# A change to a kernel

A Trainium2 kernel in Tile for eight cores. Each change is traced through the code before it is run; then its result is given, and at the end why.

## The inputs

From the reference program:

~~~python
D_MODEL = 1024
BATCH = 1
SEQ = 2048
DEPTH = 1
MIX_WIDTH = D_MODEL
ATT_WIDTH = MIX_WIDTH // 2
POOL_WIDTH = MIX_WIDTH - ATT_WIDTH
HEAD_DIM = 64
N_Q_HEADS = ATT_WIDTH // HEAD_DIM
N_KV_HEADS = 2
Q_PER_KV = N_Q_HEADS // N_KV_HEADS
KV_WIDTH = N_KV_HEADS * HEAD_DIM
Q_BLOCK = 128
GRID_W = 64
AXIS_ROPE_DIM = HEAD_DIM // 2
ROPE_THETA = 10000.0
POOL_WINDOWS = (2, 4, 8, 16)
N_POOL_GROUPS = len(POOL_WINDOWS)
POOL_GROUP_DIM = POOL_WIDTH // N_POOL_GROUPS
IN_PROJ_WIDTH = ATT_WIDTH + 2 * KV_WIDTH + POOL_WIDTH
D_FF = 2816
CONV_W = 3
N_MOD = 6
EPS = 1e-6
kernel_name = "hybrid_gqa_pool_convffn_adaln_block"
_drawn_inputs = setup_float32
def setup_float32(seed: int = 0) -> dict:
    key = jax.random.key(0)
    ks = jax.random.split(key, 16)
    f32 = jnp.float32
    nrm = lambda k, shape, s: jax.random.normal(k, shape, f32) * s
    return {
        "x": nrm(ks[0], (BATCH, SEQ, D_MODEL), 1.0),
        "c": nrm(ks[1], (BATCH, D_MODEL), 1.0),
        "w_ada": nrm(ks[2], (DEPTH, D_MODEL, N_MOD * D_MODEL), 0.5 * D_MODEL ** -0.5),
        "b_ada": nrm(ks[3], (DEPTH, N_MOD * D_MODEL), 0.01),
        "norm1_g": 1.0 + nrm(ks[4], (DEPTH, D_MODEL), 0.02),
        "w_in": nrm(ks[5], (DEPTH, D_MODEL, IN_PROJ_WIDTH), D_MODEL ** -0.5),
        "q_norm_g": 1.0 + nrm(ks[6], (DEPTH, HEAD_DIM), 0.02),
        "k_norm_g": 1.0 + nrm(ks[7], (DEPTH, HEAD_DIM), 0.02),
        "w_pool": nrm(ks[8], (DEPTH, N_POOL_GROUPS, POOL_GROUP_DIM, POOL_GROUP_DIM), POOL_GROUP_DIM ** -0.5),
        "pool_scale": 1.0 + nrm(ks[9], (DEPTH, POOL_WIDTH), 0.1),
        "w_out": nrm(ks[10], (DEPTH, MIX_WIDTH, D_MODEL), MIX_WIDTH ** -0.5),
        "norm2_g": 1.0 + nrm(ks[11], (DEPTH, D_MODEL), 0.02),
        "w_up": nrm(ks[12], (DEPTH, D_MODEL, 2 * D_FF), D_MODEL ** -0.5),
        "conv_w": nrm(ks[13], (DEPTH, CONV_W, 2 * D_FF), CONV_W ** -0.5),
        "conv_b": nrm(ks[14], (DEPTH, 2 * D_FF), 0.01),
        "w_down": nrm(ks[15], (DEPTH, D_FF, D_MODEL), D_FF ** -0.5),
    }
def setup_float32(seed=0):
    import zlib
    import numpy as np
    out = dict(_drawn_inputs(seed))
    spreads = {}
    factors = {'b_ada': 5.252,
     'norm1_g': 8.0,
     'q_norm_g': 8.0,
     'k_norm_g': 8.0,
     'pool_scale': 2.97,
     'norm2_g': 8.0,
     'conv_b': 34.441}
    for name, (base, spread) in spreads.items():
        noise = np.random.default_rng([zlib.crc32(name.encode()), seed]).standard_normal(out[name].shape)
        drawn = base * np.exp(spread * noise) if base else spread * noise
        out[name] = __import__('jax').numpy.asarray(drawn.astype(out[name].dtype))
    for name, factor in factors.items():
        out[name] = (out[name] * factor).astype(out[name].dtype)
    return out
def setup_inputs():
    return {k: jnp.asarray(v).astype(jnp.bfloat16) for k, v in setup_float32(0).items()}
~~~

## The kernel

This version passes the check below. Parts that the changes do not touch are left out, as marked.

~~~python
import numpy as np
import concourse.bass as bass
from concourse import mybir
from concourse.libnrt import PhysicalAddress, get_dma_mask_from_physical, logical_to_physical_core_id
F32 = mybir.dt.float32
BF = mybir.dt.bfloat16
FH = mybir.dt.float16
ACT = mybir.ActivationFunctionType
ALU = mybir.AluOpType
AX = mybir.AxisListType
NC = 8
T = 2048
D = 1024
TL = T // NC
KC = D // 128
DFF = 2816
MF = DFF // 128
EPS = 1e-6
GRP = [list(range(NC))]
WINS = (2, 4, 8, 16)
MA = 16
WARM = 18
MSC = 128.0
MSC2 = float(np.array([MSC, MSC], np.float16).view(np.float32)[0])
def input_shard_spec():
    sh = ("core_a", "core_b", "hbm")
    return {"c": (None, sh), "w_ada": (None, sh, None)}
ORDER = list(range(0, 64)) + list(range(192, 256)) + list(range(64, 192))
def _table():
# ... lines 30 to 32 left out
    inv = (1.0 / (np.float32(10000.0) ** (np.arange(0, 32, 2, dtype=np.float32) / np.float32(32)))).astype(np.float32)
    ar, ac = row[:, None] * inv[None], col[:, None] * inv[None]
    cr, sr, cc, sc = np.cos(ar), np.sin(ar), np.cos(ac), np.sin(ac)
    rope = np.concatenate([cr, cr, cc, cc, -sr, sr, -sc, sc], axis=1).astype(np.float32)
    order = np.array(ORDER)
    tab = np.zeros((NC, 128, 384), np.float32)
# ... lines 39 to 57 left out
def kernel(tc, ins, outs):
# ... lines 59 to 62 left out
    band_d = nc.inline_tensor(bands, name="const_band")
    bandh_d = nc.inline_tensor(bands_h, name="const_band_h")
    sync_dep = mybir.DependencyInfo(mybir.DependencyClass.Sync, mybir.DependencyReason.DATA)
    def after(inst, prev):
        tc.add_manual_dep(inst.ins, prev.ins.name, sync_dep, reason="order of loads")
        return inst
    with (
        tc.sbuf_pool(name="c", bufs=1) as cp,
        tc.sbuf_pool(name="xw", bufs=1, reuse_waits="tile") as xp,
        tc.sbuf_pool(name="uw", bufs=1, reuse_waits="tile") as up_,
    ):
        pid = nc.sync.partition_id()
# ... lines 75 to 79 left out
        ep = ep_cm.__enter__()
        def banks(tag, n, bufs):
            return lambda name=tag, dt=F32: pp.tile([128, n * (512 if dt == F32 else 1024)], dt, name=name, tag=tag, bufs=bufs)
        psA, psB, psV, psT = banks("a", 2, 2), banks("b", 1, 2), banks("v", 1, 1), banks("t", 1, 1)
        mk = ep.tile([128, TL], FH, name="mk")
        mva = ep.tile([128, 2, 2, 65], BF, name="mva")
        KA = xp.tile([128, NC, 2, TL], FH, name="KA", offset=32768)
        VA = ep.tile([128, NC, 260], BF, name="VA")
        qA = [ep.tile([128, 4, 2, 128], FH, name=f"qA{t}") for t in range(2)]
        zt = [ep.tile([128, 128], FH, name=f"z{i}") for i in range(2)]
        hx = cp.tile([128, 10, 16], BF, name="hx")
        mhalf = cp.tile([128, 8], F32, name="mhalf")
        def constants():
            nc.vector.memset(mhalf[:], -0.5)
            nc.vector.memset(mva[:], 1.0)
            for t in range(2):
                nc.vector.memset(qA[t][64:128, :, 0, :], 0.0)
                nc.vector.memset(qA[t][0:64, :, 1, :], 0.0)
                nc.vector.memset(zt[t][:], 0.0)
                nc.vector.memset(hx[:, 9 * t, :], 0.0)
        x = ins["x"]
        one = cp.tile([128, 1], F32, name="one")
        nc.vector.memset(one[:], 1.0)
        warm = cp.tile([128, 1], F32, name="warm")
        nc.scalar.activation(warm[:], one[:], ACT.Exp)
        constants()
        c_sb = cp.tile([128, 1], BF, name="c_sb")
        nc.sync.dma_start(out=c_sb[:], in_=ins["c"][:, :].rearrange("o p -> p o"))
        wa = xp.tile([128, 6 * D], BF, name="wa", offset=0)
        nc.sync.dma_start(out=wa[:, 0 : 2 * D], in_=ins["w_ada"][0, :, 0 : 2 * D])
        xt = [cp.tile([128, D], BF, name=f"xt{i}") for i in range(2)]
        xh = cp.tile([16, D], BF, name="xh")
        tab = cp.tile([128, 384], F32, name="tab")
        base = nc.sync.snap(pid * TL)
        nc.sync.dma_start(out=xt[0][0:64, :], in_=x[0, bass.ds(base, 64), :])
        nc.sync.dma_start(out=xt[0][64:128, :], in_=x[0, bass.ds(base + 192, 64), :])
        nc.sync.dma_start(out=xt[1][:, :], in_=x[0, bass.ds(base + 64, 128), :])
        nc.scalar.dma_start(out=tab[:], in_=tab_d[bass.ds(nc.scalar.snap(pid_a * 128), 128), :])
        hl = nc.scalar.snap((pid_a * TL + (T - 8)) % T)
        hr = nc.scalar.snap((pid_a * TL + TL) % T)
        nc.scalar.dma_start(out=xh[0:8, :], in_=x[0, bass.ds(hl, 8), :])
        nc.scalar.dma_start(out=xh[8:16, :], in_=x[0, bass.ds(hr, 8), :])
        idf = tab[:, 0:128]
        rope = tab[:, 128:384].rearrange("p (t c) -> p t c", t=2)
        r1 = cp.tile([68, 128], BF, name="r1")
        r2 = cp.tile([128, 128], BF, name="r2")
        r3 = cp.tile([48, 128], BF, name="r3")
        gqk = cp.tile([128, 2, 64], BF, name="gqk")
        cwr = ins["conv_w"][0].flatten().rearrange("(a b) -> a b", b=128)
        rows = lambda a: a.rearrange("(a b) -> a b", b=128)
        nc.gpsimd.dma_start(out=r1[0:48, :], in_=rows(ins["b_ada"][0, :]))
        nc.gpsimd.dma_start(out=r1[48:56, :], in_=rows(ins["norm1_g"][0, :]))
        nc.gpsimd.dma_start(out=r1[56:64, :], in_=rows(ins["norm2_g"][0, :]))
        nc.gpsimd.dma_start(out=r1[64:68, :], in_=rows(ins["pool_scale"][0, :]))
        nc.gpsimd.dma_start(out=gqk[:, 1, :], in_=ins["k_norm_g"][0:1, :].to_broadcast([128, 64]))
        nc.gpsimd.dma_start(out=gqk[:, 0, :], in_=ins["q_norm_g"][0:1, :].to_broadcast([128, 64]))
        wi = xp.tile([128, KC, 1280], BF, name="wi", offset=12288)
        wiv = ins["w_in"][0].rearrange("(k p) n -> p k n", p=128)
        nc.sync.dma_start(out=wi[:, :, 512:768], in_=wiv[:, :, 512:768])
        ce = cp.tile([128, 1], F32, name="ce")
        nc.scalar.activation(ce[:], c_sb[:], ACT.Exp, scale=-1.0)
        nc.vector.tensor_scalar(ce[:], ce[:], 1e38, 1.0, ALU.min, ALU.add)
        cr = cp.tile([128, 1], F32, name="cr")
        nc.vector.reciprocal(cr[:], ce[:])
        ca = cp.tile([128, 1], FH, name="ca")
        nc.vector.tensor_mul(ca[:], c_sb[:], cr[:])
        nc.vector.memset(KA[64:128, :, 0, :].bitcast(F32), MSC2)
        nc.vector.memset(KA[0:64, :, 1, :].bitcast(F32), MSC2)
        idh = cp.tile([128, 128], FH, name="idh")
        nc.vector.tensor_copy(idh[:], idf)
        idb = cp.tile([128, 128], BF, name="idb")
        nc.vector.tensor_copy(idb[:], idf)
        sel = cp.tile([8, 8, 128], FH, name="sel")
        nc.gpsimd.tensor_copy(sel[:], idf[0:8, 0:8].unsqueeze(2).to_broadcast([8, 8, 128]))
        mods = cp.tile([128, 48], F32, name="mods")
        ptl = cp.tile([128, 48], F32, name="ptl")
        pta = [cp.tile([128, NC, 16], F32, name="pta0"), cp.tile([128, NC, 32], F32, name="pta1")]
        def ada_mm(i):
            lo, hi = ((0, 16), (16, 48))[i]
            ps = psV("ada")
            for t in range(lo, hi):
                nc.tensor.matmul(ps[:, t : t + 1], lhsT=wa[:, t * 128 : (t + 1) * 128], rhs=ca[:], start=True, stop=True)
            (nc.vector.tensor_copy if i == 0 else nc.scalar.copy)(ptl[:, lo:hi], ps[:, lo:hi])
        def ada_ag(i):
            lo, hi = ((0, 16), (16, 48))[i]
            with tc.collective(replica_groups=GRP, shared_outs=[pta[i][:]], sems=1) as cc:
                inc = cc.remote_dma_broadcast_einops(pta[i][:], ptl[:, lo:hi], remote_sem=cc.sems[0], repeat="R p f -> S p R f")
                trig = cc.last_trigger
                cc.wait_inc(cc.sems[0], inc, acquire=[pta[i][:]])
            return trig
        def ada_sum(i):
            lo, hi = ((0, 16), (16, 48))[i]
            nc.vector.tensor_reduce(mods[:, lo:hi], pta[i][:].rearrange("p r t -> p t r"), AX.X, ALU.add)
            nc.vector.tensor_add(mods[:, lo:hi], mods[:, lo:hi], cols[:, lo:hi])
        cols = cp.tile([128, 68], F32, name="cols")
        cwc = cp.tile([128, 176], F32, name="cwc")
        pst = psT("rt", BF)
        nc.tensor.transpose(pst[:, 0:68], r1[:, :], idb[0:68, 0:68])
        nc.vector.tensor_copy(cols[:], pst[:, 0:68])
        ada_mm(0)
        wps = psA("warm")
        for i in range(WARM):
            nc.tensor.matmul(wps[:, 0:256], lhsT=wa[:, 0:128], rhs=wa[:, 0:256], start=True, stop=True)
        trig = ada_ag(0)
        ada_sum(0)
        for o in (0, 256):
            after(nc.sync.dma_start(out=wi[:, :, o : o + 256], in_=wiv[:, :, o : o + 256]), trig)
        after(nc.sync.dma_start(out=wa[:, 2 * D : 6 * D], in_=ins["w_ada"][0, :, 2 * D : 6 * D]), trig)
        for o in (768, 1024):
            after(nc.sync.dma_start(out=wi[:, :, o : o + 256], in_=wiv[:, :, o : o + 256]), trig)
        band = up_.tile([128, 2, 4, TL], FH, name="band", offset=57344)
        bandh = up_.tile([16, 4, TL], FH, name="bandh", offset=61440)
        after(nc.sync.dma_start(out=band[:], in_=band_d[bass.ds(nc.sync.snap(pid * 128), 128), :].rearrange("p (t g q) -> p t g q", t=2, g=4)), trig)
        after(nc.sync.dma_start(out=bandh[:], in_=bandh_d[bass.ds(nc.sync.snap(pid * 16), 16), :].rearrange("p (g q) -> p g q", g=4)), trig)
        wpl = cp.tile([128, 4, 128], BF, name="wpl")
        after(nc.sync.dma_start(out=wpl[:], in_=ins["w_pool"][0].rearrange("g c d -> c g d")), trig)
        n1, n2 = cols[:, 48:56], cols[:, 56:64]
        psc, cvb = cols[:, 64:68], cwc[:, 132:176]
        a1 = cp.tile([128, 8], F32, name="a1")
        nc.vector.scalar_tensor_tensor(a1[:], mods[:, 8:16], 1.0, n1, ALU.add, ALU.mult)
        b1 = mods[:, 0:8]
        if True:
            def rstd_of(ms, name, w=1, parts=128):
                r = ep.tile([128, w], F32, name=name)
                nc.vector.tensor_scalar(r[0:parts], ms, EPS, None, ALU.add)
                nc.gpsimd.tensor_tensor(r[0:parts], r[0:parts], mhalf[0:parts, 0:w], ALU.pow)
                return r
            hT = up_.tile([128, KC, 272], FH, name="hT", offset=49152)
            psx = [psB(f"xT{i}", FH)[:].rearrange("p (k c) -> p k c", k=4) for i in range(2)]
            psh = psV("xTh", FH)
            xn0 = None
            for i, (xx, p) in enumerate(((xt[0], 128), (xt[1], 128), (xh, 16))):
                ms = ep.tile([128, 1], F32, name=f"ms{i}")
                sq = ep.tile([128, D], BF, name="sq", bufs=1, tag="sq")
                nc.scalar.activation(sq[0:p], xx[0:p, :], ACT.Square, scale=1.0 / 32, accum_out=ms[0:p])
                r = rstd_of(ms[0:p], f"n1_{i}", 1, p)
                xn = ep.tile([128, D], FH, name="xn", bufs=2 if i < 2 else 1, tag="xn" if i < 2 else "xnh")
                nc.vector.tensor_scalar(xn[0:p], xx[0:p, :], r[0:p], None, ALU.mult)
                xn0 = xn if i == 0 else xn0
                for k in range(KC):
                    o = psx[k // 4][:, k % 4, i * 128 : (i + 1) * 128] if i < 2 else psh[:, k * 128 : k * 128 + p]
                    nc.tensor.transpose(o, xn[0:p, k * 128 : (k + 1) * 128], idh[0:p, 0:p])
            hraw = ep.tile([128, KC, 16], F32, name="hraw")
            nc.vector.tensor_copy(hraw[:], psh[:].rearrange("p (k c) -> p k c", k=KC)[:, :, 0:16])
            wps = psA("warm")
            for i in range(12):
                nc.tensor.matmul(wps[:, 0:256], lhsT=idh[:], rhs=xn0[:, 0:256], start=True, stop=True)
            rg = cp.tile([128, 2, 2, 2, 64], F32, name="rg")
            gf = cp.tile([128, 2, 64], F32, name="gf")
            nc.gpsimd.tensor_copy(gf[:, 1, :], gqk[:, 1, :])
            nc.gpsimd.tensor_scalar(gf[:, 0, :], gqk[:, 0, :], 0.125, 0.0, ALU.mult, ALU.add)
            for z in (1, 0):
                for t in range(2):
                    nc.gpsimd.tensor_mul(rg[:, t, z, 0, :], rope[:, t, 0:64], gf[:, z, :])
                    sv = rope[:, t, 64:128].rearrange("p (a b i) -> p a b i", a=2, b=2)
                    gv = gf[:, z, :].rearrange("p (a b i) -> p a b i", a=2, b=2)
                    ov = rg[:, t, z, 1, :].rearrange("p (a b i) -> p a b i", a=2, b=2)
                    for b in range(2):
                        nc.gpsimd.tensor_mul(ov[:, :, b, :], sv[:, :, b, :], gv[:, :, 1 - b, :])
            def rope_of(ps, nh, t, z, t1, t2, eng=nc.vector):
                pv = ps.rearrange("p (h d) -> p h d", d=64)
                t1v = t1.rearrange("p (h d) -> p h d", d=64)
                eng.tensor_mul(t1v, pv, rg[:, t, z, 0, :].unsqueeze(1).to_broadcast([128, nh, 64]))
                p5 = ps.rearrange("p (h a b i) -> p h a b i", a=2, b=2, i=16)
                o5 = t2.rearrange("p (h a b i) -> p h a b i", a=2, b=2, i=16)
                s5 = rg[:, t, z, 1, :].rearrange("p (a b i) -> p a b i", a=2, b=2)
                for b in range(2):
                    eng.tensor_mul(
                        o5[:, :, :, b, :], p5[:, :, :, 1 - b, :],
                        s5[:, :, b, :].unsqueeze(1).to_broadcast([128, nh, 2, 16]),
                    )
                eng.tensor_add(t1, t1, t2)
            def mean_sq(ps, nh, name):
                sq = ep.tile([128, 512], F32, name="rsq", bufs=1, tag="rsq")
                nc.scalar.activation(sq[:, 0 : nh * 64], ps, ACT.Square, scale=0.125)
                ss = ep.tile([128, nh], F32, name=name)
                nc.vector.tensor_reduce(ss[:], sq[:, 0 : nh * 64].rearrange("p (h d) -> p h d", d=64), AX.X, ALU.add)
                return rstd_of(ss[:], name + "r", nh)
            qp = [ep.tile([128, 512], FH, name=f"qp{t}") for t in range(2)]
            kr = ep.tile([128, 2, 128], FH, name="kr")
            kt1 = ep.tile([128, 2, 128], F32, name="kt1")
            kt2 = ep.tile([128, 2, 128], F32, name="kt2")
            ksq = ep.tile([128, 2, 128], F32, name="ksq")
            kss = ep.tile([128, 4], F32, name="kss")
            def q_mm(t, ps, ks):
                for k in ks:
                    nc.tensor.matmul(ps, lhsT=hT[:, k, t * 128 : (t + 1) * 128], rhs=wi[:, k, 0:512], start=k == 0, stop=k == KC - 1)
            def q_rope(t, ps):
                r = mean_sq(ps, 8, f"q{t}")
                t1 = ep.tile([128, 512], F32, name="rt1", bufs=1, tag="rt1")
                t2 = ep.tile([128, 512], F32, name="rt2", bufs=1, tag="rt2")
                rope_of(ps, 8, t, 0, t1[:], t2[:])
                nc.vector.tensor_mul(
                    qp[t][:].rearrange("p (j g d) -> p j g d", g=2, d=64), t1[:].rearrange("p (g j d) -> p j g d", g=2, d=64),
                    r[:].rearrange("p (g j) -> p j g", g=2).unsqueeze(3).to_broadcast([128, 4, 2, 64]),
                )
            def q_rope_pool(t, ps):
                q = ep.tile([128, 512], F32, name="q_sb")
                nc.scalar.copy(q[:], ps)
                r = mean_sq(q[:], 8, f"q{t}")
                t1 = ep.tile([128, 512], F32, name="rt1", bufs=1, tag="rt1")
                t2 = ep.tile([128, 512], F32, name="rt2", bufs=1, tag="rt2")
                rope_of(q[:], 8, t, 0, t1[:], t2[:], nc.gpsimd)
                nc.gpsimd.tensor_mul(
                    qp[t][:].rearrange("p (j g d) -> p j g d", g=2, d=64), t1[:].rearrange("p (g j d) -> p j g d", g=2, d=64),
                    r[:].rearrange("p (g j) -> p j g", g=2).unsqueeze(3).to_broadcast([128, 4, 2, 64]),
                )
            def q_T(t):
                pt = psT("qT", FH)
                for j in range(4):
                    nc.tensor.transpose(pt[:, j * 128 : (j + 1) * 128], qp[t][:, j * 128 : (j + 1) * 128], idh[:])
                ptv = pt[:, 0:512].rearrange("p (j c) -> p j c", j=4)
                nc.vector.tensor_copy(qA[t][0:64, :, 0, :], ptv[0:64])
                nc.vector.tensor_copy(qA[t][64:128, :, 1, :], ptv[64:128])
            ut = [up_.tile([128, 512], FH, name=f"ut{i}", offset=53504 + i * 1024) for i in range(3)]
            pooled = up_.tile([128, 4, TL], BF, name="pooled", offset=63488)
            cat = ep.tile([128, 2, KC, 128], BF, name="cat")
            catT = [cat[:, t] for t in range(2)]
            def pool_in(t, ps, ks):
                p, c0 = (128, t * 128) if t < 2 else (16, 256)
                for k in ks:
                    nc.tensor.matmul(ps[0:p, 0:512], lhsT=hT[:, k, c0 : c0 + p], rhs=wi[:, k, 768:1280], start=k == 0, stop=k == KC - 1)
                if ks[-1] == KC - 1:
                    nc.scalar.copy(ut[t][0:p, :], ps[0:p, 0:512])
            def pool_sums(h):
                ps = (psV, psT)[h]("sums", F32)
                for i in range(2):
                    g = 2 * h + i
                    for t in range(3):
                        p = 128 if t < 2 else 16
                        rhs = band[:, t, g, :] if t < 2 else bandh[:, g, :]
                        nc.tensor.matmul(ps[:, i * 256 : (i + 1) * 256], lhsT=ut[t][0:p, g * 128 : (g + 1) * 128], rhs=rhs, start=t == 0, stop=t == 2)
                nc.scalar.copy(pooled[:, 2 * h : 2 * h + 2, :], ps[:].rearrange("p (g q) -> p g q", g=2))
            def pool_mix(h):
                ps = (psV, psT)[h]("pmix", F32)
                for i in range(2):
                    g = 2 * h + i
                    nc.tensor.matmul(ps[:, i * 256 : (i + 1) * 256], lhsT=wpl[:, g, :], rhs=pooled[:, g, :], start=True, stop=True)
                for i in range(2):
                    g = 2 * h + i
                    nc.scalar.mul(cat[:, :, 4 + g, :], ps[:, i * 256 : (i + 1) * 256].rearrange("p (t q) -> p t q", t=2), psc[:, g : g + 1])
            ht = ep.tile([128, KC, 16], F32, name="ht")
            def halo_h():
                nc.vector.tensor_mul(ht[:], hraw[:], a1[:].unsqueeze(2).to_broadcast([128, KC, 16]))
                nc.vector.tensor_add(hT[:, :, 256:272], ht[:], b1.unsqueeze(2).to_broadcast([128, KC, 16]))
            ORDERED = {mybir.EngineType.PE, mybir.EngineType.Activation, mybir.EngineType.DVE}
            ms_cm = tc.manual_schedule(engines=ORDERED)
            ms_cm.__enter__()
            for k in range(4):
                nc.vector.tensor_scalar(hT[:, k, 0:256], psx[0][:, k, :], a1[:, k : k + 1], b1[:, k : k + 1], ALU.mult, ALU.add)
                nc.scalar.activation(hT[:, k + 4, 0:256], psx[1][:, k, :], ACT.Identity, scale=a1[:, k + 4 : k + 5], bias=b1[:, k + 4 : k + 5])
            kvp = [psV("kv0"), psT("kv1")]
            for i, k in enumerate((0, 4, 1, 5, 2, 6, 3, 7)):
                for t in range(2):
                    nc.tensor.matmul(kvp[t][:, 0:256], lhsT=hT[:, k, t * 128 : (t + 1) * 128], rhs=wi[:, k, 512:768], start=i == 0, stop=i == KC - 1)
            q0 = psA("q0")[:, 0:512]
            q1 = psA("q1")[:, 0:512]
            q_mm(0, q0, range(8))
            halo_h()
            for t in range(2):
                nc.scalar.activation(ksq[:, t, :], kvp[t][:, 0:128], ACT.Square, scale=0.125)
            nc.vector.tensor_reduce(kss[:], ksq[:].rearrange("p t (h d) -> p (t h) d", d=64), AX.X, ALU.add)
            krs = rstd_of(kss[:], "kss_r", 4)
            for t in range(2):
                rope_of(kvp[t][:, 0:128], 2, t, 1, kt1[:, t, :], kt2[:, t, :])
            for t in range(2):
                nc.scalar.copy(mva[:, t, :, 0:64], kvp[t][:, 128:256].rearrange("p (g d) -> p g d", g=2))
            nc.vector.tensor_mul(
                kr[:].rearrange("p t (h d) -> p (t h) d", d=64), kt1[:].rearrange("p t (h d) -> p (t h) d", d=64),
                krs[:].unsqueeze(2).to_broadcast([128, 4, 64]),
            )
            q_mm(1, q1, range(2))
            pt = psT("kT", FH)
            for t in range(2):
                nc.tensor.transpose(pt[:, t * 128 : (t + 1) * 128], kr[:, t, :], idh[:])
            nc.scalar.copy(mk[:], pt[:, 0:256])
            cc_cm = tc.collective(replica_groups=GRP, shared_outs=[KA[:], VA[:], pta[1][:]], sems=3)
            cc = cc_cm.__enter__()
            i1 = cc.remote_dma_broadcast_einops(KA[0:64, :, 0, :], mk[0:64, :], remote_sem=cc.sems[0], repeat="R p f -> S p R f")
            i1 += cc.remote_dma_broadcast_einops(KA[64:128, :, 1, :], mk[64:128, :], remote_sem=cc.sems[0], repeat="R p f -> S p R f")
            i2 = cc.remote_dma_broadcast_einops(VA[:], mva[:].rearrange("p t g d -> p (t g d)"), remote_sem=cc.sems[1], repeat="R p f -> S p R f")
            q_mm(1, q1, range(2, 8))
            q_rope(0, q0)
            ada_mm(1)
            i3 = cc.remote_dma_broadcast_einops(pta[1][:], ptl[:, 16:48], remote_sem=cc.sems[2], repeat="R p f -> S p R f")
            trig = cc.last_trigger
            q_rope_pool(1, q1)
            u0, u1 = psB("u0"), psB("u1")
            pool_in(0, u0, range(5))
            q_T(0)
            pool_in(0, u0, range(5, 8))
            pool_in(1, u1, range(8))
            cc.wait_inc(cc.sems[0], i1, acquire=[KA[:]])
            cc.wait_inc(cc.sems[1], i2, acquire=[VA[:]])
            cc.wait_inc(cc.sems[2], i3, acquire=[pta[1][:]])
            cc_cm.__exit__(None, None, None)
            chain = [trig] * 3
            def load(o, i):
                d = after(nc.sync.dma_start(out=o, in_=i), chain[-3])
                chain.append(d)
            att = [ep.tile([128, 8, 64], BF, name=f"att{t}") for t in range(2)]
            units = [(t, j) for t in range(2) for j in range(4)]
            mxs = {}
            def scores(c):
                u, ch = divmod(c, 4)
                t, j = units[u]
                if ch == 0:
                    mxs[u] = ep.tile([128, 4, 2], F32, name="mx", bufs=2, tag="mx")
                ps = psA("s")[:].rearrange("p (g n) -> p g n", g=2)
                for g in range(2):
                    p = slice(64 * g, 64 * g + 64)
                    nc.tensor.matmul(ps[:, 1 - g, :], lhsT=qA[t][p, j, g, :], rhs=KA[p, 2 * ch : 2 * ch + 2, g, :], start=True, stop=True)
                nc.vector.tensor_reduce(mxs[u][:, ch, :], ps, AX.X, ALU.max)
            def row_max(u):
                m2 = ep.tile([128, 2], F32, name="m2", bufs=2, tag="m2")
                nc.vector.tensor_reduce(m2[:], mxs[u][:].rearrange("p c g -> p g c"), AX.X, ALU.max)
                nc.vector.tensor_scalar(zt[u % 2][:].rearrange("p (a b) -> p a b", a=2)[:, :, 0], m2[:], -1.0 / MSC, None, ALU.mult)
            def max_rows(u):
                t, j = units[u]
                pz = psT("zT", FH)
                nc.tensor.transpose(pz[:, 0:128], zt[u % 2][:], idh[:])
                nc.scalar.copy(qA[t][64:128, j, 0, :], pz[64:128, 0:128])
                nc.scalar.copy(qA[t][0:64, j, 1, :], pz[0:64, 0:128])
            def probs(u, kp):
# ... lines 404 to 411 left out
                pe = ep.tile([128, 512], BF, name="pe", tag="pe", bufs=7)
                nc.scalar.activation(pe[:], st[:], ACT.Exp)
                return pe
            def values(kp, pe, pv):
                for i in range(4):
                    kk, g = i // 2, i % 2
                    nc.tensor.matmul(
                        pv[:, g * 65 : g * 65 + 65], lhsT=pe[:, i * 128 : (i + 1) * 128],
                        rhs=VA[:, kp, kk * 130 + g * 65 : kk * 130 + g * 65 + 65],
                        start=kp == 0 and i == 0, stop=kp == 7 and i >= 2, skip_group_check=True,
                    )
            def normalise(u, pv):
                t, j = units[u]
                pvv = pv[:, 0:130].rearrange("p (g d) -> p g d", g=2)
                rs = ep.tile([128, 2], F32, name="rs", bufs=2, tag="rs")
                nc.vector.reciprocal(rs[:], pvv[:, :, 64])
                nc.vector.tensor_mul(
                    att[t][:].rearrange("p (g j) d -> p g j d", g=2)[:, :, j, :], pvv[:, :, 0:64],
                    rs[:].unsqueeze(2).to_broadcast([128, 2, 64]),
                )
            def conv_cols():
                pc = psT("ct", BF)
                nc.tensor.transpose(pc[:, 0:128], r2[:, :], idb[:])
                nc.tensor.transpose(pc[:, 128:176], r3[:, :], idb[0:48, 0:48])
                nc.scalar.copy(cwc[:], pc[:, 0:176])
            a2 = ep.tile([128, 8], F32, name="a2")
            b2 = mods[:, 24:32]
            gb = [ep.tile([128, D], FH, name="g1bc"), cp.tile([128, D], FH, name="g2bc")]
            g1b, g2b = gb
            gc = [ep.tile([128, 8], FH, name=f"gc{i}") for i in range(2)]
            gr = ep.tile([8, 2, 128], FH, name="gr")
            def gates():
                nc.vector.scalar_tensor_tensor(a2[:], mods[:, 32:40], 1.0, n2, ALU.add, ALU.mult)
                for i, o in ((0, 16), (1, 40)):
                    nc.vector.tensor_copy(gc[i][:], mods[:, o : o + 8])
            def gates_T():
                pg = psT("gT", FH)
                for i in range(2):
                    nc.tensor.transpose(pg[0:8, i * 128 : (i + 1) * 128], gc[i][:], idh[:])
                nc.scalar.copy(gr[:], pg[0:8, 0:256].rearrange("p (i c) -> p i c", i=2))
            def gate_bc(i, n):
                ps = psT("gbc", F32)
                for k in range(4):
                    nc.tensor.matmul(ps[:, k * 128 : (k + 1) * 128], lhsT=sel[:, n * 4 + k, :], rhs=gr[:, i, :], start=True, stop=True)
                nc.scalar.copy(gb[i][:, n * 512 : (n + 1) * 512], ps[:])
            x1 = [cp.tile([128, D], FH, name=f"x1_{t}") for t in range(2)]
            h2T = cp.tile([128, KC, 258], BF, name="h2T")
            hm = ep.tile([128, 16], BF, name="hm")
            def att_cols(t, ks):
                af = att[t][:].rearrange("p h d -> p (h d)")
                pt = psT("attT", BF)
                for i, k in enumerate(ks):
                    nc.tensor.transpose(pt[:, i * 128 : (i + 1) * 128], af[:, k * 128 : (k + 1) * 128], idb[:])
                nc.scalar.copy(catT[t][:, ks[0] : ks[-1] + 1 : ks[1] - ks[0], :], pt[:, 0 : len(ks) * 128].rearrange("p (k c) -> p k c", c=128))
            def mix_part(t, n, ps, ks, last):
                for k in ks:
                    nc.tensor.matmul(ps, lhsT=catT[t][:, k, :], rhs=wo[:, k, n * 512 : (n + 1) * 512], start=t == 0 and k == 4, stop=last and k == ks[-1])
            def fold_gate(n):
                for k in (4, 5, 6, 7, 0, 1, 2, 3):
                    w = wo[:, k, n * 512 : (n + 1) * 512]
                    nc.gpsimd.tensor_mul(w, w, g1b[:, n * 512 : (n + 1) * 512])
            def mix_x(t, n, ps):
                nc.tensor.matmul(ps, lhsT=idb[:], rhs=xt[t][:, n * 512 : (n + 1) * 512], start=True, stop=False)
            def squares(t, n, ps):
                if n == 0:
                    n2r[t] = ep.tile([128, 2], F32, name=f"s2_{t}")
                sq = ep.tile([128, 512], BF, name="sq2", bufs=2, tag="sq2")
                nc.scalar.activation(sq[:], ps, ACT.Square, scale=1.0 / 32, accum_out=n2r[t][:, n : n + 1])
            def add_x(n, ps):
                sl = slice(n * 512, (n + 1) * 512)
                nc.vector.tensor_add(x1[0][:, sl], ps, xt[0][:, sl])
            def copy_x1(t, n, ps):
                (nc.scalar.copy if t and n else nc.vector.tensor_copy)(x1[t][:, n * 512 : (n + 1) * 512], ps)
            n2r = {}
            dgs = {}
            def norm2_rstd(t, between=None):
                ss = n2r[t]
                s1 = ep.tile([128, 1], F32, name=f"s3_{t}")
                nc.vector.tensor_add(s1[:], ss[:, 0:1], ss[:, 1:2])
                r = rstd_of(s1[:], f"n2_{t}")
                if between:
                    between()
                dgs[t] = ep.tile([128, 128], FH, name=f"dg{t}")
                nc.vector.tensor_scalar(dgs[t][:], idh[:], r[:], None, ALU.mult)
            def norm2_T(t, h, ps):
                for i in range(4):
                    k = 4 * h + i
                    nc.tensor.matmul(ps[:, i * 128 : (i + 1) * 128], lhsT=x1[t][:, k * 128 : (k + 1) * 128], rhs=dgs[t][:], start=True, stop=True)
                n2r[t, h] = ps
            def norm2_out(t, ks):
                for k in ks:
                    s = n2r[t, k // 4][:, k % 4 * 128 : k % 4 * 128 + 128]
                    if t == 0:
                        o = h2T[:, k, 1:257].rearrange("p (a b) -> p a b", b=64)[:, 0:4:3, :]
                        nc.vector.tensor_scalar(o, s.rearrange("p (a b) -> p a b", b=64), a2[:, k : k + 1], b2[:, k : k + 1], ALU.mult, ALU.add)
                    elif k >= 4:
                        nc.scalar.activation(h2T[:, k, 65:193], s, ACT.Identity, scale=a2[:, k : k + 1], bias=b2[:, k : k + 1])
                    else:
                        nc.vector.tensor_scalar(h2T[:, k, 65:193], s, a2[:, k : k + 1], b2[:, k : k + 1], ALU.mult, ALU.add)
            def halo():
                nc.vector.tensor_copy(hm[:, 0:8], h2T[:, :, 1])
                nc.vector.tensor_copy(hm[:, 8:16], h2T[:, :, 256])
                with tc.collective(replica_groups=GRP, shared_outs=[hx[:]], sems=1) as cc:
                    inc = cc.remote_dma_broadcast_einops(hx[:, 1:9, :], hm[:], remote_sem=cc.sems[0], repeat="R p f -> S p R f")
                    cc.wait_inc(cc.sems[0], inc, acquire=[hx[:]])
            def halo_in():
                nc.gpsimd.tensor_copy(h2T[:, :, 0], hx[:, bass.ds(pid_p, 1), 8:16].rearrange("p o k -> p (o k)"))
                nc.gpsimd.tensor_copy(h2T[:, :, 257], hx[:, bass.ds(pid_p + 2, 1), 0:8].rearrange("p o k -> p (o k)"))
            mix = {}
            plan = {}
            def at(slot, f, *args):
                plan.setdefault(slot, []).append((f, args))
            def mix_start(t, n):
                if t == 0:
                    mix[t, n] = psT("mix", F32)[:]
                else:
                    mix[t, n] = psA("mix")[:, 0:512]
# ... lines 529 to 538 left out
            for n in range(2):
                at(38 + 8 * n, mix_start, 0, n)
                for i, ks in enumerate(((4, 5), (6, 7), (0, 1), (2, 3))):
                    at(38 + 8 * n + i, lambda n, ks, i: mix_part(0, n, mix[0, n], ks, i == 3), n, ks, i)
                at(42 + 8 * n, lambda n: add_x(n, mix[0, n]), n)
                at(43 + 8 * n, lambda n: squares(0, n, x1[0][:, n * 512 : (n + 1) * 512]), n)
            at(51, att_cols, 1, (0, 2))
            at(52, norm2_rstd, 0)
            for h in range(2):
                at(54 + 2 * h, lambda h: norm2_T(0, h, psT("h2T")), h)
                for i in range(2):
                    at(54 + 2 * h + i, norm2_out, 0, (4 * h + 2 * i, 4 * h + 2 * i + 1))
            at(58, halo)
            at(59, halo_in)
            for n in range(2):
                at(52 + n, mix_start, 1, n)
                at(52 + n, lambda n: mix_x(1, n, mix[1, n]), n)
                for i, ks in enumerate(((4, 5), (6, 7), (0, 2))):
                    at(54 + 2 * i + n, lambda n, ks: mix_part(1, n, mix[1, n], ks, False), n, ks)
            if True:
                scores(0)
                scores(1)
                u2 = psB("u2")
                pool_in(2, u2, range(4))
                scores(2)
                pool_in(2, u2, range(4, 8))
                scores(3)
                pool_sums(0)
                load(r2[:, :], cwr[0:128, :])
                load(r3[0:4, :], cwr[128:132, :])
                load(r3[4:48, :], rows(ins["conv_b"][0, :]))
                wo = cp.tile([128, KC, D], BF, name="wo")
                wov = ins["w_out"][0].rearrange("(k p) n -> p k n", p=128)
                for k in range(0, KC, 2):
                    load(wo[:, k : k + 2, :], wov[:, k : k + 2, :])
                wuv = ins["w_up"][0].rearrange("(k p) (z n) -> p k z n", p=128, z=2)
                wua = [up_.tile([128, KC, 2, 256], BF, name=f"wua{i}", offset=i * 8192) for i in range(MA // 2)]
                for i in range(MA // 2):
                    for z in range(2):
                        load(wua[i][:, :, z, :], wuv[:, :, z, i * 256 : (i + 1) * 256])
                wdv = ins["w_down"][0].rearrange("(k p) n -> p k n", p=128)
                wd0 = xp.tile([128, 16, D], BF, name="wd0", offset=0)
                for k in range(0, 16, 4):
                    load(wd0[:, k : k + 4, :], wdv[:, k : k + 4, :])
                row_max(0)
                scores(4)
# ... lines 585 to 590 left out
                def pv_step(s2):
                    u2, kp2 = divmod(s2, 8)
                    if kp2 == 0:
                        pvs[u2] = psV("pv")
                    values(kp2, pes.pop(s2), pvs[u2])
# ... lines 596 to 632 left out
        with tc.sbuf_pool(name="late", bufs=1, reuse_waits="tile") as lp, tc.psum_pool(name="ps2", bufs=1, reuse_waits="tile") as p2:
            wub = lp.tile([128, KC, 2, (MF - MA) * 128], BF, name="wub")
            for z in range(2):
                nc.sync.dma_start(out=wub[:, :, z, :], in_=wuv[:, :, z, MA * 128 :])
            wd1 = xp.tile([128, 6, D], BF, name="wd1", offset=32768)
# ... lines 638 to 640 left out
            aT = lp.tile([128, MF, TL], BF, name="aT")
            turn = [2]
            def bank(name):
                turn[0] += 1
                return p2.tile([128, 512], F32, name=name, offset=(turn[0] - 1) % 8 * 2048)
            for m in range(MF):
                pss = [bank("u") for _ in range(2)]
                res = []
                for z, f in enumerate((m, MF + m)):
# ... lines 650 to 653 left out
                    t0 = lp.tile([128, TL], F32, name="t0", tag="t0", bufs=2)
# ... lines 655 to 657 left out
                    t2 = lp.tile([128, TL], F32 if z == 0 else BF, name="t2", tag=f"t2{z}", bufs=3)
                    nc.vector.scalar_tensor_tensor(t2[:], ps[:, 2:258], cw(2), t0[:], ALU.mult, ALU.add)
                    res.append(t2)
                sg = lp.tile([128, TL], BF, name="sg", tag="sg", bufs=3)
# ... lines 662 to 665 left out
            evs = [up_.tile([128, NC, w], BF, name=f"ev{i}", offset=i * 8192) for i, (t, c0, w) in enumerate(pieces)]
            ov = out[0].rearrange("(r s) d -> s r d", s=TL)
            with tc.collective(replica_groups=GRP, shared_outs=[e[:] for e in evs], sems=len(pieces)) as cc:
                for i, (t, c0, w) in enumerate(pieces):
# ... lines 670 to 673 left out
                    to = lp.tile([128, 512], F32, name="to", bufs=2, tag="to")
                    nc.vector.tensor_mul(to[:, 0:w], ps[:, 0:w], g2b[:, sl])
                    ob = lp.tile([128, w], BF, name=f"ob{i}")
                    nc.vector.tensor_add(ob[:], to[:, 0:w], x1[t][:, sl])
                    ev = evs[i]
                    for arm in tc.SwitchCoreId([mybir.EngineType.Pool, mybir.EngineType.SP], n=128):
# ... lines 680 to 687 left out
                        else:
# ... lines 689 to 691 left out
                            )
                            cc.wait_entry_barrier(synchronizes=[ev[:]])
                            cc.wait_inc(cc.sems[i], inc, acquire=[ev[:]])
                            sp = ((0, 64, 0), (64, 128, 192)) if t == 0 else ((0, 128, 64),)
                            for p0, p1, s0 in sp:
# ... lines 697 to 699 left out
~~~

## The check

Each version is built for the chip and then run in the instruction-level simulator with its race detector on. The run must end, and the outputs must be finite and agree with the reference within bounds. A version can fail by a data race, a semaphore race, a deadlock, NaN or inf, wrong values, a read of memory that it has not written, or a refusal by the build. The simulator fills memory that was never written with NaN and refuses most reads of bytes that still belong to an earlier tile. Tile gives a tile its slot at its first write; tiles of one tag take their slots in the order in which the code first writes them, while other ready work may be reordered; a deadlock over slots is found when the kernel is built.

## Change 1, to the kernel above

~~~diff
--- before.py
+++ after.py
@@ -19,7 +19,7 @@
 GRP = [list(range(NC))]
 WINS = (2, 4, 8, 16)
 MA = 16
-WARM = 18
+WARM = 14
 MSC = 128.0
 MSC2 = float(np.array([MSC, MSC], np.float16).view(np.float32)[0])
 def input_shard_spec():
@@ -97,6 +97,9 @@
                 nc.vector.memset(qA[t][0:64, :, 1, :], 0.0)
                 nc.vector.memset(zt[t][:], 0.0)
                 nc.vector.memset(hx[:, 9 * t, :], 0.0)
+        ORDERED = {mybir.EngineType.PE, mybir.EngineType.Activation, mybir.EngineType.DVE, mybir.EngineType.Pool}
+        ms_cm = tc.manual_schedule(engines=ORDERED)
+        ms_cm.__enter__()
         x = ins["x"]
         one = cp.tile([128, 1], F32, name="one")
         nc.vector.memset(one[:], 1.0)
@@ -135,7 +138,6 @@
         nc.gpsimd.dma_start(out=gqk[:, 0, :], in_=ins["q_norm_g"][0:1, :].to_broadcast([128, 64]))
         wi = xp.tile([128, KC, 1280], BF, name="wi", offset=12288)
         wiv = ins["w_in"][0].rearrange("(k p) n -> p k n", p=128)
-        nc.sync.dma_start(out=wi[:, :, 512:768], in_=wiv[:, :, 512:768])
         ce = cp.tile([128, 1], F32, name="ce")
         nc.scalar.activation(ce[:], c_sb[:], ACT.Exp, scale=-1.0)
         nc.vector.tensor_scalar(ce[:], ce[:], 1e38, 1.0, ALU.min, ALU.add)
@@ -143,14 +145,6 @@
         nc.vector.reciprocal(cr[:], ce[:])
         ca = cp.tile([128, 1], FH, name="ca")
         nc.vector.tensor_mul(ca[:], c_sb[:], cr[:])
-        nc.vector.memset(KA[64:128, :, 0, :].bitcast(F32), MSC2)
-        nc.vector.memset(KA[0:64, :, 1, :].bitcast(F32), MSC2)
-        idh = cp.tile([128, 128], FH, name="idh")
-        nc.vector.tensor_copy(idh[:], idf)
-        idb = cp.tile([128, 128], BF, name="idb")
-        nc.vector.tensor_copy(idb[:], idf)
-        sel = cp.tile([8, 8, 128], FH, name="sel")
-        nc.gpsimd.tensor_copy(sel[:], idf[0:8, 0:8].unsqueeze(2).to_broadcast([8, 8, 128]))
         mods = cp.tile([128, 48], F32, name="mods")
         ptl = cp.tile([128, 48], F32, name="ptl")
         pta = [cp.tile([128, NC, 16], F32, name="pta0"), cp.tile([128, NC, 32], F32, name="pta1")]
@@ -159,44 +153,47 @@
             ps = psV("ada")
             for t in range(lo, hi):
                 nc.tensor.matmul(ps[:, t : t + 1], lhsT=wa[:, t * 128 : (t + 1) * 128], rhs=ca[:], start=True, stop=True)
-            (nc.vector.tensor_copy if i == 0 else nc.scalar.copy)(ptl[:, lo:hi], ps[:, lo:hi])
+            nc.scalar.copy(ptl[:, lo:hi], ps[:, lo:hi])
         def ada_ag(i):
             lo, hi = ((0, 16), (16, 48))[i]
-            with tc.collective(replica_groups=GRP, shared_outs=[pta[i][:]], sems=1) as cc:
-                inc = cc.remote_dma_broadcast_einops(pta[i][:], ptl[:, lo:hi], remote_sem=cc.sems[0], repeat="R p f -> S p R f")
-                trig = cc.last_trigger
-                cc.wait_inc(cc.sems[0], inc, acquire=[pta[i][:]])
-            return trig
+            cm = tc.collective(replica_groups=GRP, shared_outs=[pta[i][:]], sems=1)
+            cc = cm.__enter__()
+            inc = cc.remote_dma_broadcast_einops(pta[i][:], ptl[:, lo:hi], remote_sem=cc.sems[0], repeat="R p f -> S p R f")
+            trig = cc.last_trigger
+            cc.wait_inc(cc.sems[0], inc, acquire=[pta[i][:]])
+            return cm, trig
         def ada_sum(i):
             lo, hi = ((0, 16), (16, 48))[i]
             nc.vector.tensor_reduce(mods[:, lo:hi], pta[i][:].rearrange("p r t -> p t r"), AX.X, ALU.add)
             nc.vector.tensor_add(mods[:, lo:hi], mods[:, lo:hi], cols[:, lo:hi])
         cols = cp.tile([128, 68], F32, name="cols")
         cwc = cp.tile([128, 176], F32, name="cwc")
-        pst = psT("rt", BF)
-        nc.tensor.transpose(pst[:, 0:68], r1[:, :], idb[0:68, 0:68])
-        nc.vector.tensor_copy(cols[:], pst[:, 0:68])
         ada_mm(0)
-        wps = psA("warm")
-        for i in range(WARM):
-            nc.tensor.matmul(wps[:, 0:256], lhsT=wa[:, 0:128], rhs=wa[:, 0:256], start=True, stop=True)
-        trig = ada_ag(0)
-        ada_sum(0)
-        for o in (0, 256):
+        cc_cm, trig = ada_ag(0)
+        for o in (512, 0, 256):
             after(nc.sync.dma_start(out=wi[:, :, o : o + 256], in_=wiv[:, :, o : o + 256]), trig)
         after(nc.sync.dma_start(out=wa[:, 2 * D : 6 * D], in_=ins["w_ada"][0, :, 2 * D : 6 * D]), trig)
         for o in (768, 1024):
             after(nc.sync.dma_start(out=wi[:, :, o : o + 256], in_=wiv[:, :, o : o + 256]), trig)
+        nc.vector.memset(KA[64:128, :, 0, :].bitcast(F32), MSC2)
+        nc.vector.memset(KA[0:64, :, 1, :].bitcast(F32), MSC2)
+        idh = cp.tile([128, 128], FH, name="idh")
+        nc.vector.tensor_copy(idh[:], idf)
+        idb = cp.tile([128, 128], BF, name="idb")
+        nc.vector.tensor_copy(idb[:], idf)
+        sel = cp.tile([8, 8, 128], FH, name="sel")
+        wps = psA("warm")
+        for i in range(WARM):
+            nc.tensor.matmul(wps[:, 0:256], lhsT=wa[:, 0:128], rhs=wa[:, 0:256], start=True, stop=True)
+        pst = psT("rt", BF)
+        nc.tensor.transpose(pst[:, 0:68], r1[:, :], idb[0:68, 0:68])
+        nc.vector.tensor_copy(cols[:], pst[:, 0:68])
         band = up_.tile([128, 2, 4, TL], FH, name="band", offset=57344)
         bandh = up_.tile([16, 4, TL], FH, name="bandh", offset=61440)
-        after(nc.sync.dma_start(out=band[:], in_=band_d[bass.ds(nc.sync.snap(pid * 128), 128), :].rearrange("p (t g q) -> p t g q", t=2, g=4)), trig)
-        after(nc.sync.dma_start(out=bandh[:], in_=bandh_d[bass.ds(nc.sync.snap(pid * 16), 16), :].rearrange("p (g q) -> p g q", g=4)), trig)
         wpl = cp.tile([128, 4, 128], BF, name="wpl")
-        after(nc.sync.dma_start(out=wpl[:], in_=ins["w_pool"][0].rearrange("g c d -> c g d")), trig)
         n1, n2 = cols[:, 48:56], cols[:, 56:64]
         psc, cvb = cols[:, 64:68], cwc[:, 132:176]
         a1 = cp.tile([128, 8], F32, name="a1")
-        nc.vector.scalar_tensor_tensor(a1[:], mods[:, 8:16], 1.0, n1, ALU.add, ALU.mult)
         b1 = mods[:, 0:8]
         if True:
             def rstd_of(ms, name, w=1, parts=128):
@@ -206,23 +203,23 @@
                 return r
             hT = up_.tile([128, KC, 272], FH, name="hT", offset=49152)
             psx = [psB(f"xT{i}", FH)[:].rearrange("p (k c) -> p k c", k=4) for i in range(2)]
-            psh = psV("xTh", FH)
-            xn0 = None
-            for i, (xx, p) in enumerate(((xt[0], 128), (xt[1], 128), (xh, 16))):
+            def norm1(i, xx, p):
                 ms = ep.tile([128, 1], F32, name=f"ms{i}")
                 sq = ep.tile([128, D], BF, name="sq", bufs=1, tag="sq")
                 nc.scalar.activation(sq[0:p], xx[0:p, :], ACT.Square, scale=1.0 / 32, accum_out=ms[0:p])
-                r = rstd_of(ms[0:p], f"n1_{i}", 1, p)
+                return rstd_of(ms[0:p], f"n1_{i}", 1, p)
+            def norm1_T(i, xx, p, r, out_of):
                 xn = ep.tile([128, D], FH, name="xn", bufs=2 if i < 2 else 1, tag="xn" if i < 2 else "xnh")
                 nc.vector.tensor_scalar(xn[0:p], xx[0:p, :], r[0:p], None, ALU.mult)
-                xn0 = xn if i == 0 else xn0
                 for k in range(KC):
-                    o = psx[k // 4][:, k % 4, i * 128 : (i + 1) * 128] if i < 2 else psh[:, k * 128 : k * 128 + p]
-                    nc.tensor.transpose(o, xn[0:p, k * 128 : (k + 1) * 128], idh[0:p, 0:p])
-            hraw = ep.tile([128, KC, 16], F32, name="hraw")
-            nc.vector.tensor_copy(hraw[:], psh[:].rearrange("p (k c) -> p k c", k=KC)[:, :, 0:16])
+                    nc.tensor.transpose(out_of(k), xn[0:p, k * 128 : (k + 1) * 128], idh[0:p, 0:p])
+                return xn
+            for i in range(2):
+                r = norm1(i, xt[i], 128)
+                xn0 = norm1_T(i, xt[i], 128, r, lambda k: psx[k // 4][:, k % 4, i * 128 : (i + 1) * 128])
+            cc_cm.__exit__(None, None, None)
             wps = psA("warm")
-            for i in range(12):
+            for i in range(8):
                 nc.tensor.matmul(wps[:, 0:256], lhsT=idh[:], rhs=xn0[:, 0:256], start=True, stop=True)
             rg = cp.tile([128, 2, 2, 2, 64], F32, name="rg")
             gf = cp.tile([128, 2, 64], F32, name="gf")
@@ -250,10 +247,10 @@
                     )
                 eng.tensor_add(t1, t1, t2)
             def mean_sq(ps, nh, name):
-                sq = ep.tile([128, 512], F32, name="rsq", bufs=1, tag="rsq")
-                nc.scalar.activation(sq[:, 0 : nh * 64], ps, ACT.Square, scale=0.125)
+                if ps is not None:
+                    nc.scalar.activation(rsq[:, 0 : nh * 64], ps, ACT.Square, scale=0.125)
                 ss = ep.tile([128, nh], F32, name=name)
-                nc.vector.tensor_reduce(ss[:], sq[:, 0 : nh * 64].rearrange("p (h d) -> p h d", d=64), AX.X, ALU.add)
+                nc.vector.tensor_reduce(ss[:], rsq[:, 0 : nh * 64].rearrange("p (h d) -> p h d", d=64), AX.X, ALU.add)
                 return rstd_of(ss[:], name + "r", nh)
             qp = [ep.tile([128, 512], FH, name=f"qp{t}") for t in range(2)]
             kr = ep.tile([128, 2, 128], FH, name="kr")
@@ -261,11 +258,12 @@
             kt2 = ep.tile([128, 2, 128], F32, name="kt2")
             ksq = ep.tile([128, 2, 128], F32, name="ksq")
             kss = ep.tile([128, 4], F32, name="kss")
+            rsq = ep.tile([128, 512], F32, name="rsq")
             def q_mm(t, ps, ks):
                 for k in ks:
                     nc.tensor.matmul(ps, lhsT=hT[:, k, t * 128 : (t + 1) * 128], rhs=wi[:, k, 0:512], start=k == 0, stop=k == KC - 1)
             def q_rope(t, ps):
-                r = mean_sq(ps, 8, f"q{t}")
+                r = mean_sq(None, 8, f"q{t}")
                 t1 = ep.tile([128, 512], F32, name="rt1", bufs=1, tag="rt1")
                 t2 = ep.tile([128, 512], F32, name="rt2", bufs=1, tag="rt2")
                 rope_of(ps, 8, t, 0, t1[:], t2[:])
@@ -322,9 +320,9 @@
             def halo_h():
                 nc.vector.tensor_mul(ht[:], hraw[:], a1[:].unsqueeze(2).to_broadcast([128, KC, 16]))
                 nc.vector.tensor_add(hT[:, :, 256:272], ht[:], b1.unsqueeze(2).to_broadcast([128, KC, 16]))
-            ORDERED = {mybir.EngineType.PE, mybir.EngineType.Activation, mybir.EngineType.DVE}
-            ms_cm = tc.manual_schedule(engines=ORDERED)
-            ms_cm.__enter__()
+            rh = norm1(2, xh, 16)
+            ada_sum(0)
+            nc.vector.scalar_tensor_tensor(a1[:], mods[:, 8:16], 1.0, n1, ALU.add, ALU.mult)
             for k in range(4):
                 nc.vector.tensor_scalar(hT[:, k, 0:256], psx[0][:, k, :], a1[:, k : k + 1], b1[:, k : k + 1], ALU.mult, ALU.add)
                 nc.scalar.activation(hT[:, k + 4, 0:256], psx[1][:, k, :], ACT.Identity, scale=a1[:, k + 4 : k + 5], bias=b1[:, k + 4 : k + 5])
@@ -334,8 +332,11 @@
                     nc.tensor.matmul(kvp[t][:, 0:256], lhsT=hT[:, k, t * 128 : (t + 1) * 128], rhs=wi[:, k, 512:768], start=i == 0, stop=i == KC - 1)
             q0 = psA("q0")[:, 0:512]
             q1 = psA("q1")[:, 0:512]
+            psh = psB("xTh", FH)
+            norm1_T(2, xh, 16, rh, lambda k: psh[:, k * 128 : k * 128 + 16])
             q_mm(0, q0, range(8))
-            halo_h()
+            cc_cm = tc.collective(replica_groups=GRP, shared_outs=[KA[:], VA[:], pta[1][:]], sems=3)
+            cc = cc_cm.__enter__()
             for t in range(2):
                 nc.scalar.activation(ksq[:, t, :], kvp[t][:, 0:128], ACT.Square, scale=0.125)
             nc.vector.tensor_reduce(kss[:], ksq[:].rearrange("p t (h d) -> p (t h) d", d=64), AX.X, ALU.add)
@@ -348,27 +349,29 @@
                 kr[:].rearrange("p t (h d) -> p (t h) d", d=64), kt1[:].rearrange("p t (h d) -> p (t h) d", d=64),
                 krs[:].unsqueeze(2).to_broadcast([128, 4, 64]),
             )
-            q_mm(1, q1, range(2))
+            q_mm(1, q1, range(4))
+            nc.scalar.activation(rsq[:], q0, ACT.Square, scale=0.125)
             pt = psT("kT", FH)
             for t in range(2):
                 nc.tensor.transpose(pt[:, t * 128 : (t + 1) * 128], kr[:, t, :], idh[:])
             nc.scalar.copy(mk[:], pt[:, 0:256])
-            cc_cm = tc.collective(replica_groups=GRP, shared_outs=[KA[:], VA[:], pta[1][:]], sems=3)
-            cc = cc_cm.__enter__()
             i1 = cc.remote_dma_broadcast_einops(KA[0:64, :, 0, :], mk[0:64, :], remote_sem=cc.sems[0], repeat="R p f -> S p R f")
             i1 += cc.remote_dma_broadcast_einops(KA[64:128, :, 1, :], mk[64:128, :], remote_sem=cc.sems[0], repeat="R p f -> S p R f")
             i2 = cc.remote_dma_broadcast_einops(VA[:], mva[:].rearrange("p t g d -> p (t g d)"), remote_sem=cc.sems[1], repeat="R p f -> S p R f")
-            q_mm(1, q1, range(2, 8))
+            q_mm(1, q1, range(4, 8))
             q_rope(0, q0)
             ada_mm(1)
             i3 = cc.remote_dma_broadcast_einops(pta[1][:], ptl[:, 16:48], remote_sem=cc.sems[2], repeat="R p f -> S p R f")
             trig = cc.last_trigger
-            q_rope_pool(1, q1)
+            hraw = ep.tile([128, KC, 16], F32, name="hraw")
+            nc.vector.tensor_copy(hraw[:], psh[:].rearrange("p (k c) -> p k c", k=KC)[:, :, 0:16])
             u0, u1 = psB("u0"), psB("u1")
             pool_in(0, u0, range(5))
             q_T(0)
             pool_in(0, u0, range(5, 8))
-            pool_in(1, u1, range(8))
+            halo_h()
+            q_rope_pool(1, q1)
+            nc.gpsimd.tensor_copy(sel[:], idf[0:8, 0:8].unsqueeze(2).to_broadcast([8, 8, 128]))
             cc.wait_inc(cc.sems[0], i1, acquire=[KA[:]])
             cc.wait_inc(cc.sems[1], i2, acquire=[VA[:]])
             cc.wait_inc(cc.sems[2], i3, acquire=[pta[1][:]])
@@ -557,13 +560,18 @@
                     at(54 + 2 * i + n, lambda n, ks: mix_part(1, n, mix[1, n], ks, False), n, ks)
             if True:
                 scores(0)
+                pool_in(1, u1, range(4))
                 scores(1)
+                pool_in(1, u1, range(4, 8))
                 u2 = psB("u2")
                 pool_in(2, u2, range(4))
                 scores(2)
                 pool_in(2, u2, range(4, 8))
                 scores(3)
                 pool_sums(0)
+                load(band[:], band_d[bass.ds(nc.sync.snap(pid * 128), 128), :].rearrange("p (t g q) -> p t g q", t=2, g=4))
+                load(bandh[:], bandh_d[bass.ds(nc.sync.snap(pid * 16), 16), :].rearrange("p (g q) -> p g q", g=4))
+                load(wpl[:], ins["w_pool"][0].rearrange("g c d -> c g d"))
                 load(r2[:, :], cwr[0:128, :])
                 load(r3[0:4, :], cwr[128:132, :])
                 load(r3[4:48, :], rows(ins["conv_b"][0, :]))
~~~

### Trace

1. Hunks in order.
 - `WARM` goes from 18 to 14.
 - `manual_schedule` is entered before `x = ins["x"]`, with Pool added to the ordered engines.
 - The early `wi[:, :, 512:768]` load leaves and joins the loop `(512, 0, 256)` after `trig`.
 - The KA memsets, `idh` and `idb` move after `ada_ag(0)`; the `sel` copy moves after `q_rope_pool`.
 - `ada_mm` evacuates with ACT only. `ada_ag` returns an open collective, exited after the first two norms.
 - The `rt` transpose and the warm matmuls move behind `idb`. The loads of `band`, `bandh` and `wpl` leave that spot; `a1` and `ada_sum(0)` move down.
 - Norm 1 splits into `norm1` and `norm1_T`; `psh` moves from tag v to tag b; `hraw` is copied later; the second warm loop has 8 trips.
 - `rsq` becomes one ep tile, squared from `q0` by a separate ACT instruction.
 - The KA/VA/pta1 collective is entered earlier; `q_mm(1)` splits at 4; `halo_h` moves late; `pool_in(1)` goes between `scores`.
 - Three `load(...)` calls for `band`, `bandh`, `wpl` follow `pool_sums(0)`.

2. Does every early reader of the moved constants still come after its writer? `norm1_T` reads `idh`, written by `nc.vector.tensor_copy(idh[:], idf)` above it. The transpose of `r1` reads `idb`, copied just above, and `cols` follows. `ada_sum(0)` reads `cols` and `pta[0]`, both earlier in code. `a1` is written after `ada_sum(0)` and before the four hT trips. `b1` is only a view of `mods`. `sel` is written before the printed `gate_bc` definition, and its use is in planned work. These close by code order, which gives Tile its read-after-write edges.

3. Can the tag b PSUM slots lock? Two slots hold `xT0` and `xT1`. The third tile, `psh`, is first written by PE in `norm1_T(2, ...)`, after the kv matmuls. It takes the slot of `xT0`, whose last reads are the four DVE `tensor_scalar` writes of hT, issued earlier. The kv matmuls wait on those same hT writes, so no cycle forms. `u0` takes the `xT1` slot, whose ACT reads are earlier. `u1` takes the `psh` slot, freed by the `hraw` copy, which precedes `halo_h` on DVE. `u2` takes the `u0` slot, freed by the ACT copy into `ut[0]`, which comes before the scores. Closed.

4. Tags a, v and t. Tag a runs warm, warm, q0, q1, then scores. `scores(0)` needs `q0` gone: its readers are the `rsq` Square and `q_rope(0, q0)`, both earlier. `scores(1)` needs `q1` gone: its reader is `nc.scalar.copy(q[:], ps)` in `q_rope_pool`, earlier on ACT and dependent only on `q_mm(1)`. Tag v runs ada, kv0, ada; kv0 is read by ksq, rope and `mva` before `ada_mm(1)`. Tag t runs rt, kv1, kT, qT, each evacuated before the next write. No wait points forward.

5. Is `rsq` overwritten while in use? ACT squares q0 into it, DVE reduces it in `mean_sq(None, ...)`, and later the Pool variant passes `q[:]`, squares again and reduces again. Tile puts the second square behind the first reduction. The Pool variant's Pool instructions read `q`, `rg` and `r` in SBUF, so no PSUM operand reaches GpSimd, which the Trainium skill's PSUM page forbids.

6. Can Pool's fixed order stall the first collective? `ada_mm(0)` needs `wa` and `ca`, whose loads and arithmetic wait on nothing from that collective. The first two rstd `pow` operations come after its wait in code. The broadcast waits on `ptl`, filled by ACT before the norms, so that wait can end. For the second collective, mk, `mva` and `ptl` are each filled before their trigger in code; `wa[:, 2*D:6*D]` is ordered behind the first trigger only. Which engine carries each wait is not printed; no cycle is visible.

7. Does entering the second collective early break KA? The two memsets write halves `[64:128, :, 0, :]` and `[0:64, :, 1, :]`, while the broadcasts fill the complementary halves. Both memsets precede `__enter__`. Closed.

8. Who writes `band`, `bandh` and `wpl` before their first read? Before the change, the three `after(nc.sync.dma_start(out=band[:] ...), trig)` style lines stood above norm 1. They are removed, and the tiles alone remain: `band = up_.tile(...)`. A `tile()` call writes no bytes. The new writers are the three `load(...)` calls, and the lines around them read `scores(3)`, `pool_sums(0)`, `load(band[:], ...)`.

9. Is `pool_sums(0)` deferred through `plan`? No: it is a direct call at that spot, not `at(slot, pool_sums, 0)`. Its trips, with h = 0:
 - i = 0, g = 0, t = 0 reads `band[:, 0, 0, :]`; t = 1 reads `band[:, 1, 0, :]`; t = 2 reads `bandh[:, 0, :]`.
 - i = 1, g = 1 reads `band[:, 0, 1, :]`, `band[:, 1, 1, :]` and `bandh[:, 1, :]`.
 All six matmuls are traced before any DMA into these tiles.

10. Could the scheduler run the load first regardless? Dependencies follow the traced order of accesses. The read comes first, so the later DMA becomes a write after a read and must wait for these matmuls. PE is also in `ORDERED`. Nothing in `load` reverses this: `after(..., chain[-3])` only adds waits on the trigger or on earlier loads.

11. Could another write have filled these bytes? `band` occupies 57344 to 61440 (2·4·256·2 = 4096 bytes) and `bandh` 61440 to 63488. hT ends at 49152 + 4352 = 53504, the `ut` tiles end at 56576, and `pooled` starts at 63488. The `wua` tiles that reach there are loaded later. No printed earlier write covers them, and bytes of another tile would not be band data either. The first matmul of `pool_sums(0)` therefore reads memory that no write of its tile has reached.

12. `wpl` is read in `pool_mix`, whose call is not printed; it is not needed for the finding.

13. Weighing: steps 2 to 7 show no earlier fault. Step 9 is certain on every schedule: `band` is read before its only load. A read of unwritten memory is the expected report. Less likely, the builder objects to a tile read before its first write, or the NaN is reported downstream instead.

Verdict before the run: it reads memory that it has not written, or goes out of bounds (chance of passing: 3 in 100).

### Result

The version read memory that it had not written, or went out of bounds.

~~~text
concourse.bass_interp.WorkerFailure: Worker process crashed during simulation: 1 (exit code 1), 2 (exit code 1), 3 (exit code 1), 4 (exit code 1), 5 (exit code 1), 6 (exit code 1), 7 (exit code 1), 8 (exit code 1)
Worker 1 raised RuntimeError: Attempt to read data for sbuf tensor band_233 (id: 41) accessed memory that's uninitialized
(The other workers' errors are in this exception's `raised`, and on stderr.)
~~~

## Trying a fix

Step 9 found this: `band_233` (id: 41) in the message of worker 1 is `band`, read by `pool_sums(0)` before its load. `bandh` has the same slip. A repair must trace the loads of both before that call; `wpl` keeps its place beside them.

~~~diff
--- before.py
+++ after.py
@@ -569,8 +569,8 @@
                 pool_in(2, u2, range(4, 8))
                 scores(3)
-                pool_sums(0)
                 load(band[:], band_d[bass.ds(nc.sync.snap(pid * 128), 128), :].rearrange("p (t g q) -> p t g q", t=2, g=4))
                 load(bandh[:], bandh_d[bass.ds(nc.sync.snap(pid * 16), 16), :].rearrange("p (g q) -> p g q", g=4))
                 load(wpl[:], ins["w_pool"][0].rearrange("g c d -> c g d"))
+                pool_sums(0)
                 load(r2[:, :], cwr[0:128, :])
                 load(r3[0:4, :], cwr[128:132, :])
~~~

The six matmuls of `pool_sums(0)` now wait for the loads of `band` and `bandh`. The dependency added to those loads is on the trigger held in `chain`, which depends on no pooling work, so no cycle forms. The byte ranges and the number of loads stay as they were. The remaining risk is a fault in the reordered collectives or in Pool's fixed order that the first report hid; the printed lines show none. Chance of passing: 87 in 100.

The patched version passed the check.

The pass confirms the cause: with the loads traced first, `pool_sums(0)` reads loaded bytes. The patch cures the fault, adds no order beyond that read's need, and gives up nothing of the change, since the loads stay behind the second collective's trigger. By the code's order, calls placed as plain statements anywhere between the definition of `load` and the call would serve this read too. Moving the `wpl` load was not tested alone, and the patched version was not run on a chip.

## Why change 1 failed

The deciding rule comes from Tile's dependency tracking, which follows the order in which the code accesses a tile: a read traced first cannot wait for a later load, and the load only waits for the read.

In the passing kernel the loads ahead of norm 1 protected the same call.

A chip would be harmed: by the code's order the sums would multiply whatever those bytes held, and `pooled` would be wrong.

The trace in hindsight. Step 9 decided it, with step 10 ruling out that the load could be moved ahead of the read. The recounted byte ranges of step 11 hold.

Step 6 left open "Which engine carries each wait"; `wait_inc` by default executes nothing and holds no engine. The result settles the doubt in step 13 over whether the builder would object first: the simulator reported it. The pass of the patched version agrees with the finding of steps 2 to 7 that no other fault precedes this one.

To carry over. When a change delays a load to shift DMA traffic, find the first call that reads the tile, directly or through a helper such as `pool_sums`, and check that the load stands above that call in the code.
